# A change to a kernel

A Trainium2 kernel in raw Bass. Each change is traced through the code before it is run; then its result is given, and at the end why.

## The inputs

From the reference program:

~~~python
D_MODEL = 1024
BATCH = 1
SEQ = 256
DEPTH = 2
DEC_BATCH = 8
DEC_SEQ = 4
PAST_LEN = 2048
PAGE_SIZE = 128
D_MIX = D_MODEL
D_A = D_MIX // 4
D_B = D_MIX // 4
D_C = D_MIX // 4
D_D = D_MIX - D_A - D_B - D_C
CONV_A_W = 31
CONV_C_W = 3
CHUNK = 128
N_HEADS_B = 4
HD_B = D_B // N_HEADS_B
POOL_WINDOWS = (2, 4, 8, 16)
N_POOL_GROUPS = 4
POOL_GC = D_D // N_POOL_GROUPS
POOL_PAST = 15
D_IN = 2 * D_A + 2 * D_B + 3 * D_C + D_D
SPLIT_POINTS = (D_A, 2 * D_A, 2 * D_A + D_B, 2 * D_A + 2 * D_B, 2 * D_A + 2 * D_B + D_C,
                2 * D_A + 2 * D_B + 2 * D_C, 2 * D_A + 2 * D_B + 3 * D_C)
D_FF = (7 * D_MODEL) // 2
N_EXPERTS = 8
TOP_K = 2
MOE_BLOCK = 128
N_DENSE = (DEPTH + 1) // 2
N_MOE = DEPTH // 2
ALPHA = (2.0 * DEPTH) ** 0.25
BETA = (8.0 * DEPTH) ** -0.25
LN_EPS = 1e-5
kernel_name = "hymba_conv_gmlp_pool_deepnorm_decode"
~~~

The reference program's inputs, by name, type and shape:

~~~text
x_prompt: float32 [1, 256, 1024]
x_sample: float32 [8, 4, 1024]
state_conv_a: float32 [2, 8, 30, 256]
state_conv_c: float32 [2, 8, 2, 256]
state_pool_d: float32 [2, 8, 15, 256]
ln_in_g: float32 [1024]
ln_in_b: float32 [1024]
w_in: float32 [2, 1024, 2048]
conv_a_w: float32 [2, 31, 256]
conv_a_b: float32 [2, 256]
ln_a_g: float32 [2, 256]
ln_a_b: float32 [2, 256]
ln_v_g: float32 [2, 256]
ln_v_b: float32 [2, 256]
w_s: float32 [2, 4, 128, 128]
b_s: float32 [2, 4, 128]
conv_c_w: float32 [2, 3, 256]
w_pool: float32 [2, 4, 64, 64]
pool_scale: float32 [2, 256]
w_out: float32 [2, 1024, 1024]
ln_mix_g: float32 [2, 1024]
ln_mix_b: float32 [2, 1024]
w_ff_gate: float32 [1, 1024, 3584]
w_ff_up: float32 [1, 1024, 3584]
w_ff_down: float32 [1, 3584, 1024]
w_router: float32 [1, 1024, 8]
w_e_gate: float32 [1, 8, 1024, 3584]
w_e_up: float32 [1, 8, 1024, 3584]
w_e_down: float32 [1, 8, 3584, 1024]
ln_ffn_g: float32 [2, 1024]
ln_ffn_b: float32 [2, 1024]
~~~

## The kernel

This version passes the check below. Parts that the changes do not touch are left out, as marked.

~~~python
from contextlib import ExitStack
import numpy as np
import concourse.bass as bass
from concourse import mybir
ALU = mybir.AluOpType
ACT = mybir.ActivationFunctionType
AX_X = mybir.AxisListType.X
F32 = mybir.dt.float32
F32R = mybir.dt.float32r
I32 = mybir.dt.int32
U32 = mybir.dt.uint32
P = 128
DEPTH, D_MODEL, SEQ, DEC_BATCH, DEC_SEQ = 2, 1024, 256, 8, 4
# ... lines 14 to 26 left out
TT = 3
TC = TOKENS + 2
XW = 304
TILE_ROWS = [P, P, TOKENS - 2 * P]
# ... lines 31 to 84 left out
def build(nc, t_in, t_out):
    ctx = ExitStack()
    with ctx:
        def sb(name, shape, dt=F32):
            return ctx.enter_context(nc.sbuf_tensor(name, shape, dt))
        def sem(name):
            return ctx.enter_context(nc.semaphore(name))
# ... lines 92 to 137 left out
        r_tok = nc.alloc_sbuf_tensor_at("r_tok", [P, TT, D_MODEL], F32, offset=h_at + 2 * 4 * D_MODEL)
# ... lines 139 to 206 left out
        mix_rows = [[x_rows[:, 0, :], x_rows[:, 1, :]], [y_rows[0][:, :], y_rows[1][:, :]], [x_rows[:, 0, :], x_rows[:, 1, :]]]
        tok_rows = [x_rows[:, 0, :], x_rows[:, 1, :], r_tok[:, 2, :]]
# ... lines 209 to 241 left out
        col, at = part(ybuf, at, 8, TT)
# ... lines 243 to 246 left out
        carrier, at = part(ybuf, at, 3 * TT)
        counts, at = part(ybuf, at, N_EXPERTS)
        is_extra, at = part(ybuf, at, CAND)
        extra_rank, at = part(ybuf, at, CAND)
        picked, at = part(ybuf, at, MAX_EXTRA, CAND)
        tmp, at = part(ybuf, at, max(MAX_EXTRA, CAND) * CAND)
        tab_f, at = part(ybuf, at, 1 + MAX_EXTRA)
        assert at <= KB * TOKENS
        def const(name, dims=None):
            a, n = cst_at(name)
            v = cst[:, a:a + n]
            return v.rearrange("p (a b) -> p a b", a=dims) if dims else v
        ident = const("ident")
        before = const("before")
        ring_in = [sem(f"ring_in{i}") for i in range(SLOTS)]
        x_in = [sem("x_in0"), sem("x_in1")]
        vec_in, cst_in, par_in = sem("vec_in"), sem("cst_in"), sem("par_in")
        w_pool_in = sem("w_pool_in")
        past_a, past_c, past_d = sem("past_a"), sem("past_c"), sem("past_d")
        ones_ready, setup = sem("ones_ready"), sem("setup")
        half_in, half_hi = sem("half_in"), sem("half_hi")
        pool_set = sem("pool_set")
        ln_mean, ln_xc, ln_sq, ln_var = sem("ln_mean"), sem("ln_xc"), sem("ln_sq"), sem("ln_var")
        ln_ve, ln_rs, ln_xn, ln_out = sem("ln_ve"), sem("ln_rs"), sem("ln_xn"), sem("ln_out")
        h_scaled, h_done, sq_summed = sem("h_scaled"), sem("h_done"), sem("sq_summed")
        x_summed = sem("x_summed")
        ln_spread = sem("ln_spread")
        z_ready, z_act, z_dve = sem("z_ready"), sem("z_act"), sem("z_dve")
        z_scaled, rstd_ready = sem("z_scaled"), sem("rstd_ready")
        bias_hi, bias_lo, gate_scaled, up_scaled = sem("bias_hi"), sem("bias_lo"), sem("gate_scaled"), sem("up_scaled")
        conv_a, conv_c = sem("conv_a"), sem("conv_c")
        first_tap_a, first_tap_c = sem("first_tap_a"), sem("first_tap_c")
        side_prod, side_sum = sem("side_prod"), sem("side_sum")
        v_turned, v_tok_act = sem("v_turned"), sem("v_tok_act")
        mixed_b, b_sum, y_b = sem("mixed_b"), sem("b_sum"), sem("y_b")
        pool_sum, pooled, mapped_d, y_d = sem("pool_sum"), sem("pooled"), sem("mapped_d"), sem("y_d")
        w_out_done, ramp_done, wide_done = sem("w_out_done"), sem("ramp_done"), sem("wide_done")
        proj_ready, r_ready, r_summed = sem("proj_ready"), sem("r_ready"), sem("r_summed")
        gate_ready, up_ready, silu_done, act_done = (sem("gate_ready"), sem("up_ready"),
                                                     sem("silu_done"), sem("act_done"))
        down_chunk = sem("down_chunk")
        st_a, st_c, st_d, st_v, st_y = sem("st_a"), sem("st_c"), sem("st_d"), sem("st_v"), sem("st_y")
        router_set, bias_logits = sem("router_set"), sem("bias_logits")
        logits_ready, logits_out, logits_turned = sem("logits_ready"), sem("logits_out"), sem("logits_turned")
        r_turned, tok_stats, mix_var, mix_rstd = sem("r_turned"), sem("tok_stats"), sem("mix_var"), sem("mix_rstd")
        mean_rstd_ready, tok_full, x_full = sem("mean_rstd_ready"), sem("tok_full"), sem("x_full")
        gb_in, rows_scaled, top_diff = sem("gb_in"), sem("rows_scaled"), sem("top_diff")
        h_tok_hi_done, h_tok_lo_done = sem("h_tok_hi_done"), sem("h_tok_lo_done")
        pad_ready, r_start = sem("pad_ready"), sem("r_start")
        counts_out = sem("counts_out")
        rows_staged, rows_out, row_sums = sem("rows_staged"), sem("rows_out"), sem("row_sums")
        row_num_set = sem("row_num_set")
        y_out, y_rows_out, token_row_ready = sem("y_out"), sem("y_rows_out"), sem("token_row_ready")
        y_rows_free = sem("y_rows_free")
        mix_rows_in = [sem(f"mix_rows_in{t}") for t in range(TT)]
        rows_mixed, y_turned, y_even, y_odd = sem("rows_mixed"), sem("y_turned"), sem("y_even"), sem("y_odd")
        less_mean_done, tok_sq, tok_var = sem("less_mean_done"), sem("tok_sq"), sem("tok_var")
        tok_rstd, tok_normed = sem("tok_rstd"), sem("tok_normed")
        slot_row_ready, x_rows_in = sem("slot_row_ready"), sem("x_rows_in")
        route, tanh_done, chosen_ready, pos_ready = (sem("route"), sem("tanh_done"),
                                                    sem("chosen_ready"), sem("pos_ready"))
        table_ready = sem("table_ready")
        chunk_done = sem("chunk_done")
        act_hi_done, act_lo_done = sem("act_hi_done"), sem("act_lo_done")
        in_hi_done, in_lo_done = sem("in_hi_done"), sem("in_lo_done")
        prods, summed_s = sem("prods"), sem("summed_s")
        pair_v, pair_v_sq, pair_a, pair_a_sq = sem("pair_v"), sem("pair_v_sq"), sem("pair_a"), sem("pair_a_sq")
        hi_done, lo_done = sem("hi_done"), sem("lo_done")
        sel_rows = sem("sel_rows")
        sel_ready, sel_w_ready, gathered = sem("sel_ready"), sem("sel_w_ready"), sem("gathered")
        x_hi_done, x_lo_done = sem("x_hi_done"), sem("x_lo_done")
        sel_turned, scat_ready = sem("sel_turned"), sem("scat_ready")
        e_silu, e_act, a_turned = sem("e_silu"), sem("e_act"), sem("a_turned")
        a_hi_done, a_lo_done = sem("a_hi_done"), sem("a_lo_done")
        y_lo_done, y_hi_done, scattered, added = (sem("y_lo_done"), sem("y_hi_done"), sem("scattered"),
                                            sem("added"))
        def prompt_of(ext, b, past):
            return ext[:, b, past:past + SEQ]
        def samples_of(ext, b, past, lo, hi):
            return ext[:, b, past + SEQ:].rearrange("p (s l) -> p s l", s=DEC_BATCH)[:, :, lo:hi]
        def sample_cols(v):
            return v[:, SEQ:TOKENS].rearrange("p (s l) -> p s l", s=DEC_BATCH)
        Y_ORDER = [6, 7, 4, 5, 2, 3, 0, 1]
        OUT_CHUNKS = [k // FPC for k in Y_ORDER[::FPC]]
        stream, whole = [], []
        proj_uses = 0
        for layer in range(DEPTH):
            for j, c in enumerate(Z_CHUNKS):
                stream.append((t_in["w_in"][layer, 0, c], z_ready, 16 * layer + FPC * (j + 1)))
            for j, c in enumerate(OUT_CHUNKS):
                whole.append(len(stream))
                done = (w_out_done, 3 * layer + j + 1) if j < 3 else (proj_ready, KB * (proj_uses + 1))
                stream.append((t_in["w_out"][layer, c, 0], *done))
            proj_uses += 1
            if layer == 0:
                for g in range(GROUPS):
                    stream.append((t_in["w_ff_gate"][0, 0, g], gate_ready, FPC * (g + 1)))
                    stream.append((t_in["w_ff_up"][0, 0, g], up_ready, FPC * (g + 1)))
                for g in range(GROUPS):
                    done = (down_chunk, FPC * (g + 1)) if g < GROUPS - 1 else (proj_ready, 8 * proj_uses + 8)
                    stream.append((t_in["w_ff_down"][0, g, 0], *done))
                proj_uses += 1
        START = len(stream)
        DENSE_AT = len(Z_CHUNKS) + KB // FPC
        DOWN_AT = DENSE_AT + 2 * GROUPS
        split = [c for c in range(START) if c not in whole]
        CUT0 = len(split)
        def cut_no(c):
            return c - sum(w < c for w in whole)
        item_chunks = []
        for g in range(E_GROUPS + 1):
            if g < E_GROUPS:
                item_chunks += [("gate", g, 0), ("gate", g, 1), ("up", g, 0), ("up", g, 1)]
            if g:
                item_chunks += [("down", g - 1, 0), ("down", g - 1, 1)]
        item_place = {c: p for p, c in enumerate(item_chunks)}
        def arrived(eng, c):
            eng.wait_ge(ring_in[c % SLOTS], 16 * (c // SLOTS + 1))
        def item_arrived(eng, i, p):
            c = START + p
            eng.wait_ge(ring_in[c % SLOTS], i * (16 * CPI // SLOTS) + 16 * (c // SLOTS + 1))
        def before_split(p):
            return [(kind, g) for g in range(E_GROUPS) for kind, at in (
                ("silu", item_place["up", g, 1] + 2),
                ("act", item_place["up", g, 1] + 3),
                ("parts", item_place["gate", g + 1, 1] + 3 if g + 1 < E_GROUPS else CPI - 1),
            ) if min(at, CPI) == p]
        SCATTER_BANKS = [6, 7, 1, 2, 3, 0]
# ... lines 375 to 381 stand in the diff
        D_ORDER = [0, 6, 7, 4, 5, 2, 3, 1]
        DEFERRED_BIAS = [vec_at("ln_in_b"), vec_at("ln_mix_b", 0), vec_at("ln_ffn_b", 0)]
        MEAN_BANK = {n: 7 if n[0] == "a" else 6 for n in LNS}
        TURNS = [(t, half) for half in range(2) for t in range(TT)]
        TURN_BANKS = [[2, 3, 0], [6, 4, 5]]
        block = ctx.enter_context(nc.Block())
        @block.sync
        def _(sp):
            xt = t_in["x_t"].rearrange("(k p) t -> p k t", p=P)
            for half in range(2):
                sp.dma_start(h[:, 4 * half:4 * half + 4, :], xt[:, 4 * half:4 * half + 4, :]).then_inc(x_in[half], 16)
            sp.dma_start(vec[:, :], t_in["vec"]).then_inc(vec_in, 16)
            for c, (src, _, _) in enumerate(stream):
                if c == 2:
                    sp.dma_start(cst[:, :], t_in["cst"]).then_inc(cst_in, 16)
                if c >= SLOTS and c - SLOTS in whole:
                    sp.wait_ge(stream[c - SLOTS][1], stream[c - SLOTS][2])
                elif c >= SLOTS:
                    sp.wait_ge(lo_done, cut_no(c - SLOTS) + 1)
                if c == 0:
                    sp.dma_start(ring[0][:, 0:CH // 2], src[:, 0:CH // 2]).then_inc(half_in, 16)
                    sp.dma_start(ring[0][:, CH // 2:CH], src[:, CH // 2:CH]).then_inc(ring_in[0], 16)
                    continue
                sp.dma_start(ring[c % SLOTS][:, :], src).then_inc(ring_in[c % SLOTS], 16)
            names = {"gate": "w_e_gate", "up": "w_e_up", "down": "w_e_down"}
            held = [p for p in range(SLOTS) if START + p - SLOTS in whole]
            sp.wait_ge(lo_done, CUT0)
            def load_item(i, expert):
                for p, (kind, g, half) in enumerate(item_chunks):
                    c = START + p
                    if p in held:
                        sp.wait_ge(stream[c - SLOTS][1], stream[c - SLOTS][2])
                    sp.wait_ge(lo_done, i * CPI + CUT0 + p - SLOTS + 1)
                    w = t_in[names[kind]][0]
                    if kind == "down":
                        src = w[bass.ds(expert, 1), 2 * g + half, 0]
                    else:
                        src = w[bass.ds(expert, 1), half, g]
                    sp.dma_start(ring[c % SLOTS][:, :], src.rearrange("e p n -> p (e n)")).then_inc(ring_in[c % SLOTS], 16)
            with sp.Fori(0, N_EXPERTS) as i:
                load_item(i, i)
            sp.wait_ge(table_ready, 1)
            n_items = sp.value_load(table[0:1, 0:1], min_val=N_EXPERTS, max_val=N_EXPERTS + MAX_EXTRA)
            with sp.If(n_items > N_EXPERTS):
                with sp.Fori(N_EXPERTS, n_items) as i:
                    expert = sp.value_load(table[0:1, bass.ds(i - (N_EXPERTS - 1), 1)],
                                           min_val=0, max_val=N_EXPERTS - 1)
                    load_item(i, expert)
            y_to = t_out["y_t"].rearrange("(k p) t -> p k t", p=P)
            for q in range(4):
                sp.wait_ge(y_even, q + 1)
# ... lines 433 to 436 left out
        def _(pe):
# ... lines 438 to 441 left out
            def token_sums(x):
                for t in range(TT):
                    rows = TILE_ROWS[t]
# ... lines 445 to 447 left out
            def ln_sums(name, x, sq, ready):
                n, nb = LNS.index(name), LN_BLOCKS[name]
                summed = name in SUMMED
                if summed:
                    use = SUMMED.index(name)
                    pe.wait_ge(r_summed, (KB - 1) * (use + 1))
                    mm(bank[MEAN_BANK[name]][:, 0:TOKENS], ones[:, :], r_sums[use], start=True, stop=False)
                left = [D_ORDER[7]] if name[:3] == "mix" else list(range(KB // 2, KB))
# ... lines 456 to 468 left out
                pe.wait_ge(sq_summed, (KB - 1) * (DEFERRED.index(name) + 1))
# ... lines 470 to 474 left out
                for t in range(TT):
                    rows = TILE_ROWS[t]
# ... lines 477 to 480 left out
            def pair_sums(name, x, sq, pair, pair_sq, use):
                n = LNS.index(name)
# ... lines 483 to 491 left out
                for t in range(TT):
                    rows = TILE_ROWS[t]
# ... lines 494 to 542 left out
            def z_first(layer, c0, norm):
# ... lines 544 to 551 left out
                pe.wait_ge(bias_lo, DEFERRED.index("ffn0") + 1)
# ... lines 553 to 583 left out
            def mixer(layer, c0, norm):
# ... lines 585 to 620 left out
                for b in range(MB):
                    for t in range(TT):
                        rows = TILE_ROWS[t]
# ... lines 624 to 670 left out
                norm = ln_sums(f"mix{layer}", r, sq_l, lambda b: pe.wait_ge(r_ready, 2 * KB * layer + KB))
                next(norm)
                return c1 + KB // FPC, norm
            def dense(c0, norm):
                first = [(which, f) for which in range(2) for f in range(FPC)]
                pe.wait_ge(lo_done, cut_no(c0) + 2)
                pe.wait_ge(bias_lo, DEFERRED.index("mix0") + 1)
# ... lines 678 to 730 left out
            def turn_rows(half):
                pe.wait_ge(r_ready, 2 * KB + (5 if half else KB))
                for t in range(TT):
                    rows = TILE_ROWS[t]
# ... lines 735 to 822 left out
            def item(i, e, x_from, after, x_next=None, tabled=False):
                n_scat = i if after == "one" else N_EXPERTS - 1
                def hidden(kind, g):
                    out = bank[2 * (g % 2) + (kind == "up")][:, 0:GC]
                    for half in range(2):
                        p = item_place[kind, g, half]
                        pe.wait_ge(lo_done, i * CPI + CUT0 + p + 1)
                        if kind == "gate" and g == 0 and after == "one":
                            pe.wait_ge(x_lo_done, x_from + half + 1)
                        for k in range(KB // 2):
                            kk = half * (KB // 2) + k
                            if kind == "gate" and g == 0 and after != "one" and kk % 2 == 0:
# ... lines 835 to 856 left out
                if not tabled:
                    pe.wait_ge(added, (n_scat + 1) * PARTS)
                hidden("gate", 0)
                if not tabled:
                    pe.wait_ge(sel_w_ready, i + 1)
                    for t in range(TT):
                        rows = TILE_ROWS[t]
# ... lines 864 to 867 left out
                for g in range(1, E_GROUPS):
# ... lines 869 to 871 left out
                    if g == 3 and after == "pair":
# ... lines 873 to 879 left out
                if after == "pair":
# ... lines 881 to 883 left out
                if after == "pair":
# ... lines 885 to 888 left out
                if after != "one":
# ... lines 890 to 892 left out
                for q in range(2):
                    for n, (t, half) in enumerate(SCATTERED):
                        rows = TILE_ROWS[t]
# ... lines 896 to 905 left out
            for j in range(PAIRS - 1):
                item(2 * j, 0, 4 * j, "hold", tabled=True)
                item(2 * j + 1, 1, 4 * j, "pair", j + 1, tabled=True)
            item(N_EXPERTS - 2, 0, 4 * (PAIRS - 1), "hold")
# ... lines 910 to 913 left out
            for t in range(TT):
                rows = TILE_ROWS[t]
                pe.wait_ge(tok_normed, t + 1)
                for k in range(KB):
                    last = nc.tensor.transpose(bank[k][:, t * P:t * P + rows], r_tok[0:rows, t, k * P:(k + 1) * P],
# ... lines 919 to 922 left out
        def _(act):
# ... lines 924 to 961 left out
            def finish(name, g, bias):
                for b in range(KB):
                    act.wait_ge(h_scaled, KB * DEFERRED.index(name) + b + 1)
# ... lines 965 to 1103 left out
            def row_full(t, half):
                rows = TILE_ROWS[t]
                A(tok_rows[t][0:rows, half * 512:(half + 1) * 512], bank[TURN_BANKS[half][t]][0:rows, :], ACT.Identity,
                  scale=rstd_tok[0:rows, t:t + 1], bias=less_mean_rstd[0:rows, t:t + 1]).then_inc(tok_full, 1)
            def row_hi(t, half):
                rows = TILE_ROWS[t]
# ... lines 1110 to 1144 left out
            A(col[:, 2, :], col[:, 2, :], ACT.Tanh, scale=0.5).then_inc(tanh_done, 1)
# ... lines 1146 to 1152 left out
            def item(i, e, after, x_next=None, n_items=None, tabled=False, held=False):
# ... lines 1154 to 1170 left out
                if after == "pair":
# ... lines 1172 to 1180 left out
                if after == "pair":
                    pair_hi(x_next, 2)
                    pair_hi(x_next, 3)
                if tabled:
# ... lines 1185 to 1187 left out
                act.wait_ge(rows_mixed, 6 if e else 4)
# ... lines 1189 to 1196 left out
            for j in range(PAIRS - 1):
                item(2 * j, 0, "hold", tabled=True, held=j > 0)
                item(2 * j + 1, 1, "pair", j + 1, tabled=True, held=True)
            item(N_EXPERTS - 2, 0, "hold", held=True)
# ... lines 1201 to 1204 left out
            for t in range(TT):
                rows = TILE_ROWS[t]
                act.wait_ge(less_mean_done, n_items * TT + t + 1)
                A(ring[t][0:rows, 0:D_MODEL], r_tok[0:rows, t, :], ACT.Square, bias=less_mean[0:rows, t:t + 1],
# ... lines 1209 to 1214 left out
        def _(dve):
# ... lines 1216 to 1223 left out
            def ln_centre(name, x):
                dve.wait_ge(ln_mean, LNS.index(name) + 1)
# ... lines 1226 to 1234 left out
            def bias_parts(bias):
                n = DEFERRED_BIAS.index(bias)
# ... lines 1237 to 1244 left out
            def centre_and_lo(name, x, g):
                dve.wait_ge(ln_mean, LNS.index(name) + 1)
# ... lines 1247 to 1251 left out
            def keep_rstd(name):
                dve.wait_ge(ln_spread, LNS.index(name) + 1)
                V.tensor_copy(rstd_bc[:, 0:TOKENS], bank[7][:, 0:TOKENS]).then_inc(rstd_ready, 1)
                dve.wait_ge(rstd_ready, DEFERRED.index(name) + 1)
# ... lines 1256 to 1258 left out
            def sum_squares(name):
                at = LN_AT[name]
                for b in range(1, KB):
                    dve.wait_ge(ln_sq, at + b + 1)
                    if b > 1:
                        dve.wait_ge(sq_summed, (KB - 1) * DEFERRED.index(name) + b - 1)
# ... lines 1265 to 1268 left out
            def ln_variance(name):
                n = LNS.index(name)
# ... lines 1271 to 1273 left out
                rows = TILE_ROWS[2]
                V.tensor_scalar(var_tok[0:rows, 2:3], bank[7][0:rows, 4:5], per, LN_EPS, ALU.mult,
                                ALU.add).then_inc(ln_ve, 1)
            def ln_scale(name, x):
                dve.wait_ge(ln_spread, LNS.index(name) + 1)
                for b in range(LN_BLOCKS[name]):
                    V.tensor_tensor(x[:, b, :], x[:, b, :], bank[7][:, 0:TOKENS], ALU.mult).then_inc(ln_xn, 1)
            def residual(use, before, order=range(KB), summed=None):
                dve.wait_ge(h_done, KB * (DEFERRED.index(before) + 1))
# ... lines 1283 to 1502 left out
            dve.wait_ge(ln_rs, LNS.index("mix0") + 1)
# ... lines 1504 to 1558 left out
            dve.wait_ge(ln_rs, LNS.index("ffn0") + 1)
# ... lines 1560 to 1569 left out
            for half in (1, 0):
                for t in range(TT):
                    rows = TILE_ROWS[t]
# ... lines 1573 to 1575 left out
            for t in range(TT):
                rows = TILE_ROWS[t]
# ... lines 1578 to 1589 left out
            def row_part(n):
                t, half = TURNS[n]
                rows, columns = slice(0, TILE_ROWS[t]), slice(half * 512, (half + 1) * 512)
                return tok_rows[t][rows, columns], (rows, t, columns)
            def tokens_low(*turns):
                for n in turns:
# ... lines 1596 to 1599 left out
                    to = h_tok_lo[at] if t < 2 else h_tok_hi[TILE_ROWS[2]:2 * TILE_ROWS[2], t, columns]
# ... lines 1601 to 1626 left out
            V.tensor_tensor(col[:, 2, :], top_value[:, :, 1], top_value[:, :, 0], ALU.subtract).then_inc(top_diff, 1)
# ... lines 1628 to 1634 left out
            few = TILE_ROWS[2]
            step(V.tensor_copy(item_pos[few:2 * few, 2, 0:2], item_pos[0:few, 2, 0:2]))
            def select(sel_at, *columns):
                for e, column in enumerate(columns):
                    for t in range(TT):
                        rows = TILE_ROWS[t]
# ... lines 1641 to 1645 left out
            def select_half(p, e):
                column = 2 * p + e
                for t in range(TT):
                    rows = TILE_ROWS[t]
# ... lines 1650 to 1661 left out
            def extra_items():
                def scale_rows(t):
                    rows = TILE_ROWS[t]
                    V.tensor_tensor(r_tok[0:rows, t, :], tok_rows[t][0:rows, :], y_rows[0][0:rows, :],
                                    ALU.mult).then_inc(rows_scaled, 1)
                def shift_rows(t):
                    rows = TILE_ROWS[t]
                    dve.wait_ge(rows_scaled, t + 1)
                    V.tensor_tensor(r_tok[0:rows, t, :], r_tok[0:rows, t, :], y_rows[1][0:rows, :],
                                    ALU.add).then_inc(rows_staged, 1)
                def start_rows(t):
                    rows = TILE_ROWS[t]
                    dve.wait_ge(rows_out, 16 + 16 * TT)
                    V.tensor_scalar(r_tok[0:rows, t, :], r_tok[0:rows, t, :], ALPHA, None, ALU.mult).then_inc(r_start, 1)
                dve.wait_ge(tanh_done, 1)
                step(V.tensor_scalar(col[:, 4, :], col[:, 2, :], -0.5, 0.5, ALU.mult, ALU.add))
                yield
                step(V.tensor_scalar(col[:, 5, :], col[:, 2, :], 0.5, 0.5, ALU.mult, ALU.add))
                yield
                yield
                step(V.tensor_tensor(item_g, hot1, over_experts(col[:, 4, :]), ALU.mult))
                yield
                step(V.tensor_tensor(hot2, hot2, over_experts(col[:, 5, :]), ALU.mult))
# ... lines 1685 to 1729 left out
                step(V.tensor_tensor(prod, picked[:, :, :],
                                     const("cand_expert").unsqueeze(1).broadcast_to([P, MAX_EXTRA, CAND]), ALU.mult))
                yield
                step(V.tensor_reduce(tab_f[:, 1:1 + MAX_EXTRA], prod, AX_X, ALU.add))
                yield
                step(V.tensor_reduce(tab_f[:, 0:1], is_extra[:, :], AX_X, ALU.add))
                yield
                step(V.tensor_scalar(tab_f[:, 0:1], tab_f[:, 0:1], float(N_EXPERTS), None, ALU.add))
                yield
                V.tensor_copy(table[0:1, :], tab_f[0:1, :]).then_inc(table_ready, 1)
                yield
                step(V.tensor_scalar(key[:, :, :], rank8, float(N_EXPERTS - TABLED), None, ALU.is_gt))
                yield
                step(V.scalar_tensor_tensor(out=logit[:, :, :], in0=item_p, scalar=float(W), in1=key[:, :, :],
                                            op0=ALU.is_lt, op1=ALU.mult))
                yield
                step(V.tensor_scalar(key[:, :, :], rank8, -float(W), float(TT * P + W * N_EXPERTS - TOKENS),
                                     ALU.mult, ALU.add))
                yield
                step(V.tensor_tensor(key[:, :, :], key[:, :, :], item_p, ALU.add))
                yield
                step(V.tensor_tensor(key[:, :, :], key[:, :, :], logit[:, :, :], ALU.mult))
                yield
                for which, at in ((hot1, 6), (chosen[:, :, :], 7)):
                    step(V.tensor_tensor(logit[:, :, :], key[:, :, :], which, ALU.mult))
                    yield
                    step(V.tensor_reduce(col[:, at, :], logit[:, :, :], AX_X, ALU.add))
                    yield
                step(V.tensor_tensor(col[:, 7, :], col[:, 7, :], col[:, 6, :], ALU.subtract))
                yield
                V.tensor_scalar(token_row[:, :, :], col[:, 6:8, :], float(TOKENS), None, ALU.add).then_inc(token_row_ready, 1)
                for t in range(TT):
                    yield
                    yield
                    start_rows(t)
            def pair_lo(p, q):
                dve.wait_ge(x_hi_done, 4 * p + q + 1)
                V.tensor_tensor(xs_lo[:, :, 2 * q:2 * q + 2, :],
                                bank[2 + q % 2][:, :].rearrange("p (k e n) -> p e k n", k=2, e=2),
                                xs_hi[:, :, 2 * q:2 * q + 2, :].bitcast(F32), ALU.subtract).then_inc(x_lo_done, 1)
            def tokens_parts(n, half):
                dve.wait_ge(x_full, 4 + 2 * (n - N_EXPERTS) + half + 1)
                full = gate_e[:, half, :].rearrange("p (k n) -> p k n", k=4)
                V.tensor_copy(xs_hi[:, 1, 4 * half:4 * half + 4, :], full).then_inc(x_hi_done, 1)
                dve.wait_ge(x_hi_done, 4 * PAIRS + 2 * (n - N_EXPERTS) + half + 1)
                V.tensor_tensor(xs_lo[:, 1, 4 * half:4 * half + 4, :], full,
                                xs_hi[:, 1, 4 * half:4 * half + 4, :].bitcast(F32), ALU.subtract).then_inc(x_lo_done, 1)
            for q in range(4):
                dve.wait_ge(x_full, q + 1)
                full = gate_e[:, q % 2, :].rearrange("p (k e n) -> p e k n", k=2, e=2)
                V.tensor_copy(xs_hi[:, :, 2 * q:2 * q + 2, :], full).then_inc(x_hi_done, 1)
# ... lines 1781 to 1797 stand in the diff
                    for t in range(TT):
                        rows = TILE_ROWS[t]
                        last = V.tensor_scalar(sel_w[0:rows, t, :], const("slot")[0:rows, :],
                                               item_pos[0:rows, t, bass.ds(i, 1)], item_gate[0:rows, t, bass.ds(i, 1)],
                                               ALU.is_equal, ALU.mult)
                    last.then_inc(sel_w_ready, 1)
                for p in range(CPI + 1):
                    for kind, g in before_split(p):
                        if kind == "act":
                            dve.wait_ge(e_silu, i * E_GROUPS + g + 1)
                            dve.wait_ge(chunk_done, i * CPI + SPLIT + item_place["up", g, 1] + 1)
                            V.tensor_tensor(gate_e[:, g % 2, :], gate_e[:, g % 2, :], bank[2 * (g % 2) + 1][:, :],
                                            ALU.mult).then_inc(e_act, 1)
                            if g == 0 and not tabled:
                                dve.wait_ge(sel_turned, i + 1)
                                V.tensor_scalar(scat[e][:, :], bank[7][:, 0:TOKENS], 0.0, None, ALU.is_gt)
                                V.tensor_reduce(slot_gate[:, e:e + 1], bank[7][:, 0:TOKENS], AX_X, ALU.max).then_inc(scat_ready, 1)
                            if g == 3 and after == "pair":
                                dve.wait_ge(row_sums, x_next)
                                V.tensor_scalar(slot_row[:, :], bank[7][:, 300:304:2], float(TOKENS), None,
                                                ALU.add).then_inc(slot_row_ready, 1)
                            if g == 3 and after == "one":
                                select(i - (N_EXPERTS - 2), bass.ds(i + 1, 1))
                        if kind == "parts":
                            dve.wait_ge(a_hi_done, i * E_GROUPS + g + 1)
                            V.tensor_tensor(a_lo[g % 2], bank[6][:, :].rearrange("p (f n) -> p f n", f=GB),
                                            a_hi[g % 2].bitcast(F32), ALU.subtract).then_inc(a_lo_done, 1)
                    if CUT_AHEAD <= p < CPI:
                        dve.wait_ge(hi_done, i * CPI + CUT0 + p + 1)
                        V.tensor_tensor(w_lo[(CUT0 + p) % SPLIT][:, :], ring[(START + p) % SLOTS][:, :],
# ... lines 1828 to 1836 stand in the diff
                    pair_lo(x_next, 0)
                    pair_lo(x_next, 1)
                def cut_next():
                    for p in range(CUT_AHEAD):
                        dve.wait_ge(hi_done, i * CPI + CPI + CUT0 + p + 1)
                        V.tensor_tensor(w_lo[(CUT0 + p) % SPLIT][:, :], ring[(START + p) % SLOTS][:, :],
                                        w_hi[(CUT0 + p) % SPLIT][:, :].bitcast(F32), ALU.subtract).then_inc(lo_done, 1)
                if n_items is None:
                    cut_next()
                if after == "pair":
                    pair_lo(x_next, 2)
                    pair_lo(x_next, 3)
                if tabled:
                    return
                for half in range(2):
                    dve.wait_ge(y_hi_done, i * 2 + half + 1)
                    V.scalar_tensor_tensor(out=y_lo[e][:, 4 * half:4 * half + 4, :],
                                           in0=bank[4 + half][:, :].rearrange("p (k n) -> p k n", k=4),
                                           scalar=slot_gate[:, e:e + 1],
                                           in1=y_hi[e][:, 4 * half:4 * half + 4, :].bitcast(F32), op0=ALU.mult,
                                           op1=ALU.subtract).then_inc(y_lo_done, 1)
                if after == "hold":
                    return
                dve.wait_ge(rows_mixed, 6)
                for n, (t, half) in enumerate(SCATTERED):
                    rows = TILE_ROWS[t]
                    dve.wait_ge(scattered, n_scat * PARTS + n + 1)
                    V.memset(carrier[:, n:n + 1], 0.0)
                    row_half = r_tok[0:rows, t, 512 * half:512 * half + 512]
                    V.tensor_tensor_reduce(out=row_half, in0=bank[SCATTER_BANKS[n]][0:rows, :], in1=row_half, scale=1.0,
                                           scalar=0.0, op0=ALU.add, op1=ALU.add,
                                           accum_out=row_sum[0:rows, 2 * t + half:2 * t + half + 1]).then_inc(added, 1)
                    if half:
                        dve.wait_ge(added, (n_scat + 1) * PARTS + n + 1)
                        V.memset(carrier[:, 2 * TT + t:2 * TT + t + 1], 0.0)
                        V.tensor_tensor_reduce(out=halves[0:rows, t, :], in0=row_sum[0:rows, 2 * t:2 * t + 2],
                                               in1=minus_half[0:rows, 0:2], scale=2.0 / D_MODEL, scalar=0.0, op0=ALU.mult,
                                               op1=ALU.add, accum_out=less_mean[0:rows, t:t + 1]).then_inc(less_mean_done, 1)
                V.memset(scat[0][:, :].bitcast(F32), 0.0)
                with dve.If(i < n_items - 1):
                    cut_next()
                    tokens_parts(i + 1, 0)
                    tokens_parts(i + 1, 1)
            V.tensor_copy(row_num[:, :, :], const("row_no").unsqueeze(2).broadcast_to([P, TT, 2])).then_inc(row_num_set, 1)
            beside = extra_items()
            for j in range(PAIRS - 1):
                item(2 * j, 0, "hold", beside=beside, tabled=True)
                item(2 * j + 1, 1, "pair", j + 1, beside=beside, tabled=True)
            for _ in beside:
                pass
            item(N_EXPERTS - 2, 0, "hold")
            dve.wait_ge(table_ready, 1)
# ... lines 1889 to 1891 left out
            def spread_of(t):
                rows = TILE_ROWS[t]
# ... lines 1894 to 1896 left out
            def norm_rows(t):
                rows = TILE_ROWS[t]
                dve.wait_ge(tok_rstd, t + 1)
                V.tensor_scalar(r_tok[0:rows, t, :], r_tok[0:rows, t, :], less_mean[0:rows, t:t + 1],
# ... lines 1901 to 1912 left out
        def _(pool):
            G = nc.gpsimd
            def layer_norm_root(name):
                n = LNS.index(name)
                pool.wait_ge(ln_ve, n + 1)
                G.tensor_tensor(rstd_tok[:, :], var_tok[:, :], minus_half[:, :], ALU.pow).then_inc(ln_rs, 1)
            G.memset(w_pool[:, :, :, :], 0.0).then_inc(pool_set, 1)
            pool.wait_ge(pool_set, 1)
            arrived(pool, 0)
            G.tensor_copy(w_hi[0][:, CH // 2:CH], ring[0][:, CH // 2:CH]).then_inc(hi_done, 1)
            def load_past(layer):
                for ext, past, src, done in ((ext_a, PAST_A, "past_a", past_a), (ext_c, PAST_C, "past_c", past_c),
                                             (ext_d, POOL_PAST, "past_d", past_d)):
                    for b in range(MB):
                        v = samples_of(ext, b, past, 0, past)
                        s = t_in[src][layer, b * P:(b + 1) * P]
                        for half in range(2):
                            lo = 4 * half
                            G.dma_start(v[:, lo:lo + 4, :], s[:, lo:lo + 4, :]).then_inc(done, 16)
# ... lines 1932 to 1934 left out
            for layer in range(DEPTH):
                for half in range(2):
                    lo = 64 * half
                    G.dma_start(w_pool[lo:lo + 64, layer, :, lo:lo + 64],
                                t_in["w_pool"][layer].rearrange("(b two) c d -> two c b d", two=2)[half]).then_inc(w_pool_in, 16)
            pool.wait_ge(par_in, PARAMS * 16)
            for layer in range(DEPTH):
                G.affine_select(out=ws_t[:, layer, :, :], in_=ws_t[:, layer, :, :], compare_op=ALU.is_ge, fill=0.0,
                                base=0, pattern=[[0, HEADS], [1, CHUNK]], channel_multiplier=-1)
            w4 = ws_s[:, :, :, :].rearrange("p l h i -> p (l h) i")
            G.affine_select(out=w4, in_=w4, compare_op=ALU.is_ge, fill=0.0, base=0,
# ... lines 1946 to 1948 left out
            G.affine_select(out=w5, in_=w5, compare_op=ALU.is_ge, fill=0.0, base=0,
                            pattern=[[0, DEPTH * HEADS], [-DEC_SEQ, DEC_BATCH], [0, DEC_SEQ]],
                            channel_multiplier=1).then_inc(setup, 1)
            def store_rows(layer, ext, past, name, done):
                for b in range(MB):
                    G.dma_start(t_out[name + "_p"][layer, b * P:(b + 1) * P], ext[:, b, SEQ:SEQ + past]).then_inc(done, 16)
                    G.dma_start(t_out[name + "_s"][layer, b * P:(b + 1) * P],
                                samples_of(ext, b, past, DEC_SEQ, DEC_SEQ + past)).then_inc(done, 16)
            for layer in range(DEPTH):
# ... lines 1958 to 1965 left out
                for b in range(MB):
                    G.dma_start(t_out["v_p"][layer, b * P:(b + 1) * P], vn[:, b, SEQ - CHUNK:SEQ]).then_inc(st_v, 16)
                    G.dma_start(t_out["v_s"][layer, b * P:(b + 1) * P], vn[:, b, SEQ:TOKENS]).then_inc(st_v, 16)
                for n in range(1, SIDE_TAPS):
                    for b in range(MB):
                        pool.wait_ge(side_prod, MB * SIDE_TAPS * layer + MB * n + b + 1)
                        if n > 1:
                            pool.wait_ge(side_sum, MB * (SIDE_TAPS - 1) * layer + MB * (n - 2) + b + 1)
                        G.tensor_tensor(acc_p[:, b, :], acc_p[:, b, :], tap_prod[n % 2][b], ALU.add).then_inc(side_sum, 1)
                pool.wait_ge(past_c, 64 * (layer + 1))
                pool.wait_ge(z_dve, 6 * layer + 4)
                store_rows(layer, ext_c, PAST_C, "conv_c", st_c)
                layer_norm_root(f"a{layer}")
                if layer + 1 < DEPTH:
                    layer_norm_root(f"mix{layer}")
                if layer + 1 < DEPTH:
                    for s in (st_a, st_c, st_d):
                        pool.wait_ge(s, 64 * (layer + 1))
                    pool.wait_ge(z_dve, 6 * (layer + 1))
                    load_past(layer + 1)
                if layer + 1 == DEPTH:
                    for s in (st_a, st_c, st_d, st_v):
                        pool.wait_ge(s, 64 * DEPTH)
                    for n in range(2):
                        G.dma_start(y_rows[n][:, :], t_in["mix_gb"][n]).then_inc(gb_in, 16)
                    pool.wait_ge(r_turned, 1)
                    for v in (h_tok_hi, h_tok_lo):
                        G.memset(v[:, 2, :].bitcast(F32), 0.0).then_inc(pad_ready, 1)
                    pool.wait_ge(mix_var, 1)
                    G.tensor_tensor(rstd_tok[:, :], var_tok[:, :], minus_half[:, :], ALU.pow).then_inc(mix_rstd, 1)
                    pool.wait_ge(pad_ready, 2)
                    pool.wait_ge(gb_in, 32)
                    pool.wait_ge(pad_ready, 2)
                    G.dma_start(token_rows[TOKENS:TT * P, :], h_tok_lo[TILE_ROWS[2]:P, 2, :].bitcast(F32)).then_inc(rows_out, 16)
                    for t in range(TT):
                        rows = TILE_ROWS[t]
                        pool.wait_ge(rows_staged, t + 1)
                        G.dma_start(token_rows[t * P:t * P + rows, :], r_tok[0:rows, t, :]).then_inc(rows_out, 16)
                    pool.sem_inc(y_rows_free, 2)
                    pool.wait_ge(rows_out, 16 + 16 * TT)
                    def fetch(out, at, done, n=TT * P):
                        G.indirect_dma_start(out=out, out_offset=None, in_=token_rows[0:n, :],
                                             in_offset=bass.IndirectOffsetOnAxis(at, 0)).then_inc(done, 16)
                    for i in range(TABLED):
                        if i % 2:
                            pair = i // 2 + 1
                            pool.wait_ge(slot_row_ready, pair)
                            for e in range(2):
                                fetch(x_rows[:, e, :], slot_row[:, e:e + 1], x_rows_in)
                        pool.wait_ge(y_out, 2 * (i + 1))
                        at = TT * P + i * W
                        G.dma_start(token_rows[at:at + W, :], y_rows[i % 2][:, :]).then_inc(y_rows_out, 16)
                        pool.wait_ge(y_rows_out, 16 * (i + 1))
# ... lines 2019 to 2031 stand in the diff
                rows = TILE_ROWS[t]
                pool.wait_ge(tok_var, t + 1)
                G.tensor_tensor(rstd_tok[0:rows, t:t + 1], var_tok[0:rows, t:t + 1], minus_half[0:rows, t:t + 1],
                                ALU.pow).then_inc(tok_rstd, 1)
            for s in (st_a, st_c, st_d, st_v):
                pool.wait_ge(s, 64 * DEPTH)
PARAMS = 3 * DEPTH + 1
_OUTS = {"y_t": (D_MODEL, TOKENS), "conv_a_p": (DEPTH, MB * P, PAST_A), "conv_a_s": (DEPTH, MB * P, DEC_BATCH, PAST_A),
         "conv_c_p": (DEPTH, MB * P, PAST_C), "conv_c_s": (DEPTH, MB * P, DEC_BATCH, PAST_C),
         "pool_d_p": (DEPTH, MB * P, POOL_PAST), "pool_d_s": (DEPTH, MB * P, DEC_BATCH, POOL_PAST),
         "v_p": (DEPTH, MB * P, CHUNK), "v_s": (DEPTH, MB * P, N_SAMPLE)}
def blocks(w, rows, cols):
    lead, (r, c) = w.shape[:-2], w.shape[-2:]
    n = len(lead)
    w = w.reshape(*lead, r // rows, rows // P, P, c // cols, cols)
    w = w.transpose(*range(n), n, n + 3, n + 2, n + 1, n + 4)
    return w.reshape(*lead, r // rows, c // cols, P, CH)
def constants():
    c = {}
    c["ident"] = np.eye(P)
    c["before"] = np.triu(np.ones((P, P)), 1)
    window = np.array([2, 4, 8, 16]).repeat(64).reshape(MB, P).T
    pos = np.concatenate([np.arange(SEQ), np.full(N_SAMPLE, SEQ)])
    c["inv_count"] = 1.0 / np.minimum(pos[None, None, :] + 1.0, window[:, :, None])
    c["slot"] = np.tile(np.arange(W), (P, 1))
    c["rank8"] = np.tile(N_EXPERTS - np.arange(N_EXPERTS), (P, 1))
    valid = np.stack([np.arange(P) < n for n in TILE_ROWS], 1)
    c["expert_no"] = np.where(valid[:, :, None], np.arange(N_EXPERTS)[None, None, :], -1)
    c["upper"] = (np.arange(P) >= 64)[:, None]
    c["extra_no"] = np.tile(np.arange(MAX_EXTRA), (P, 1))
    c["earlier"] = np.tile(np.tril(np.ones((CAND, CAND)), -1).reshape(-1), (P, 1))
    c["cand_expert"] = np.tile(np.arange(CAND) % N_EXPERTS, (P, 1))
    c["row_no"] = np.where(valid, np.arange(P)[:, None] + P * np.arange(TT)[None, :] - TOKENS, 0)
    return np.concatenate([c[n].reshape(P, size) for n, size in CST], axis=1).astype(np.float32)
def kernel(**inputs):
    import concourse.bacc as _bacc
    from concourse.bass_utils import run_bass_kernel_spmd as _run
    x = {k: np.asarray(v) for k, v in inputs.items()}
    arrays = {"cst": constants()}
    rows = np.concatenate([x["x_prompt"].reshape(SEQ, D_MODEL), x["x_sample"].reshape(N_SAMPLE, D_MODEL)])
    arrays["x_t"] = rows.T
    vecs = [x["ln_in_g"].reshape(-1, P), x["ln_in_b"].reshape(-1, P)]
    for layer in range(DEPTH):
        vecs += [x[name][layer].reshape(-1, P) for name, _ in VEC]
    arrays["vec"] = np.concatenate(vecs).T
    for name, src in (("past_a", "state_conv_a"), ("past_c", "state_conv_c"), ("past_d", "state_pool_d")):
        arrays[name] = x[src].transpose(0, 3, 1, 2)
    arrays["mix_gb"] = np.stack([np.tile(x[name][1], (P, 1)) for name in ("ln_mix_g", "ln_mix_b")])
    arrays["ws_t"] = x["w_s"].transpose(0, 1, 3, 2)
    arrays["ws_s"] = np.tile(x["w_s"][:, :, :DEC_SEQ, :DEC_SEQ].transpose(0, 1, 3, 2), (1, 1, DEC_BATCH, DEC_BATCH))
    bias = np.concatenate([x["b_s"], x["b_s"], np.tile(x["b_s"][:, :, :DEC_SEQ], (1, 1, DEC_BATCH))], axis=2)
# ... lines 2083 to 2108 left out
~~~

## The check

Each version is built for the chip and then run in the instruction-level simulator with its race detector on. The run must end, and the outputs must be finite and agree with the reference within bounds. A version can fail by a data race, a semaphore race, a deadlock, NaN or inf, wrong values, a read of memory that it has not written, or a refusal by the build. The simulator fills memory that was never written with NaN and refuses most reads of bytes that still belong to an earlier tile. The race detector takes semaphore waits and drains, with what follows from them, as order. Queue order serves between TensorE's matmuls and transposes, except in the row-tile case below; on another engine it does not order a compute instruction's write after an earlier compute instruction's read, whatever the distance. It also counts as data races, when nothing orders them, two engines on one PSUM bank and 32-partition quadrant, reads included; two matmuls from different row tiles of one tiling mode into one bank and quadrant; and two Pool instructions in which different Q7 cores both read or both write the same 16 partitions, the cores being counted from each operand's start partition. A wait on an engine's compute instruction covers its earlier compute instructions. Most reads of SBUF or PSUM bytes last written under another tensor's name are refused, padding included.

## Change 1, to the kernel above

~~~diff
--- before.py
+++ after.py
@@ -375,7 +375,6 @@
         SCATTERED = [(0, 0), (1, 0), (0, 1), (1, 1), (2, 0), (2, 1)]
         PARTS = len(SCATTERED)
         CUT_AHEAD = 2
-        MIX_AT = [13, 15, 18, 21, 29, 31]
         SELECT_AT = [11, 12]
         def in_cuts(stage):
             return KB * ["in", "mix0", "ffn0"].index(stage)
@@ -1781,17 +1780,6 @@
                 dve.wait_ge(x_hi_done, q + 1)
                 V.tensor_tensor(xs_lo[:, :, 2 * q:2 * q + 2, :], full, xs_hi[:, :, 2 * q:2 * q + 2, :].bitcast(F32),
                                 ALU.subtract).then_inc(x_lo_done, 1)
-            def mix(n):
-                t, c = n // 2, n % 2
-                rows = TILE_ROWS[t]
-                dve.wait_ge(mix_rows_in[t], 32)
-                if n:
-                    dve.wait_ge(rows_mixed, n)
-                else:
-                    dve.wait_ge(r_start, TT)
-                V.scalar_tensor_tensor(out=r_tok[0:rows, t, :], in0=mix_rows[t][c][0:rows, :],
-                                       scalar=col[0:rows, 4 + c, t:t + 1], in1=r_tok[0:rows, t, :], op0=ALU.mult,
-                                       op1=ALU.add).then_inc(rows_mixed, 1)
             def item(i, e, after, x_next=None, n_items=None, beside=iter(()), tabled=False):
                 n_scat = i if after == "one" else N_EXPERTS - 1
                 if not tabled:
@@ -1828,9 +1816,6 @@
                                         w_hi[(CUT0 + p) % SPLIT][:, :].bitcast(F32), ALU.subtract).then_inc(lo_done, 1)
                         if after == "pair" and p in SELECT_AT:
                             select_half(x_next, SELECT_AT.index(p))
-                        if after == "hold" and not tabled:
-                            if p in MIX_AT:
-                                mix(MIX_AT.index(p))
                         if tabled and (i == 0 or p % 2):
                             next(beside, None)
                 if after == "pair":
@@ -2019,13 +2004,28 @@
                         pool.sem_inc(y_rows_free, 1)
                     pool.wait_ge(token_row_ready, 1)
                     pool.wait_ge(gathered, 4 * PAIRS)
+                    def mix(n):
+                        t, c = n // 2, n % 2
+                        rows = TILE_ROWS[t]
+                        pool.wait_ge(mix_rows_in[t], 32)
+                        if n:
+                            pool.wait_ge(rows_mixed, n)
+                        else:
+                            pool.wait_ge(r_start, TT)
+                        G.scalar_tensor_tensor(out=r_tok[0:rows, t, :], in0=mix_rows[t][c][0:rows, :],
+                                               scalar=col[0:rows, 4 + c, t:t + 1], in1=r_tok[0:rows, t, :], op0=ALU.mult,
+                                               op1=ALU.add).then_inc(rows_mixed, 1)
                     for t in range(TT):
                         if t == 2:
+                            mix(0)
+                            mix(1)
                             pool.wait_ge(rows_mixed, 2)
                         rows = TILE_ROWS[t]
                         for c in range(2):
                             fetch(mix_rows[t][c][0:rows, :], token_row[0:rows, c, t:t + 1], mix_rows_in[t],
                                   TT * P + TABLED * W)
+                    for n in range(2, 2 * TT):
+                        mix(n)
                 if layer + 1 < DEPTH:
                     layer_norm_root(f"ffn{layer}")
             for t in range(TT):
~~~

### Trace

1. The hunks in order. Hunk 1 deletes `MIX_AT = [13, 15, 18, 21, 29, 31]`. Hunk 2 deletes the Vector-engine function `mix(n)` with its waits on `mix_rows_in[t]`, `rows_mixed` and `r_start`. Hunk 3 deletes its call sites in `item` for `after == "hold" and not tabled`. Hunk 4 defines `mix(n)` on Pool with `G.scalar_tensor_tensor`, calls `mix(0)`, `mix(1)` before the third pair of fetches, and `mix(2)` to `mix(5)` after it. Buffers touched are `r_tok`, `x_rows`, `y_rows` and `col`; no PSUM bank or allocation changes.

2. Names. Is anything left dangling? `MIX_AT` was used only in the removed hunk among printed lines. The new function uses `mix_rows`, `col`, `r_tok`, `rows_mixed`, `r_start`, all made in the outer scope or already used from it. The `rows` assigned inside `mix` is local, so the loop's own `rows` is untouched, and it is set after the calls anyway.

3. Operands. `mix_rows[t][c]` is a view of `x_rows` or `y_rows`, which are indirect-DMA destinations. The Trainium skill on PSUM says DMA cannot reach PSUM and GpSimd cannot either, so these must be in SBUF. `r_tok` comes from `alloc_sbuf_tensor_at`. `col` is a part of `ybuf`, which DVE writes and `token_row`, the offsets of Pool's fetches, is computed from; its allocation line is left out, but it is cut with `part(ybuf, ...)` under `assert at <= KB * TOKENS`, a size far beyond the 16 KiB PSUM partition (8 × 288 × 4 = 9,216 bytes would in fact fit). That size argument is wrong; the space of `ybuf` is not shown. However, its name and the many small tables suggest SBUF, and nothing printed contradicts it.

4. Is the instruction itself legal on Pool? It multiplies by a per-partition `[rows, 1]` fp32 scalar and adds a second fp32 tensor. The Trainium skill lists `TENSOR_TENSOR`, `memset`, copy and others on GPSIMD, but does not say whether the three-operand form is accepted. No printed line closes this; a refusal remains possible. The start partitions are all 0 and the dtypes all fp32.

5. First trip, n=0: t=0, c=0, 128 rows. Pool has issued `fetch` for t=0 (two DMAs into `x_rows[:, 0]`, `x_rows[:, 1]`, each 16) and t=1 (two into `y_rows`). `pool.wait_ge(mix_rows_in[0], 32)` is met only when both t=0 DMAs have fully landed, since each adds 16 to a semaphore used only for that t. `pool.wait_ge(r_start, TT)` needs 3, given by the three `start_rows`.

6. Who writes the inputs before? `start_rows(t)` scales `r_tok[0:rows, t, :]` by ALPHA after `rows_out` reaches 64, and its increments follow the `step` writes of `col[:, 4, :]` and `col[:, 5, :]` on DVE. A wait on an engine's compute instruction covers its earlier compute instructions, so both `col` columns and `r_tok` are ordered before `mix(0)` across engines. Later mixes follow the same queue and the chain of `rows_mixed` waits.

7. n=1: `rows_mixed` ≥ 1, so the read of `r_tok[:, 0]` follows `mix(0)`'s write. The Trainium skill on GPSIMD warns that consecutive Pool instructions are no barrier between Q7 cores; here the explicit semaphore wait stands in, and start partition 0 gives each core the same 16 partitions.

8. Then `pool.wait_ge(rows_mixed, 2)` and `fetch` into `x_rows` for t=2. Both readers of the old `x_rows` rows have completed, so the overwrite is ordered. Middle trip n=2: t=1, waits `mix_rows_in[1]` ≥ 32 and `rows_mixed` ≥ 2. Last trip n=5: t=2, 32 rows, waits `mix_rows_in[2]` ≥ 32 and `rows_mixed` ≥ 5. Six increments in all, from one engine, each waited before the next: no semaphore race.

9. Can a cycle form? Pool waits `r_start` 3, which DVE issues inside `extra_items`, and `for _ in beside: pass` empties that generator before `item(N_EXPERTS - 2, 0, "hold")`. `start_rows` needs only `rows_out`, whose DMAs Pool issues far earlier; `token_row_ready` is issued by DVE before them. `gathered` was awaited at the same place before. ACT's `act.wait_ge(rows_mixed, 6 if e else 4)` and DVE's `dve.wait_ge(rows_mixed, 6)` now depend on Pool, which before its mixes waits on nothing that stands behind these waits. No cycle.

10. The removed DVE waits: did anything lean on them? The `r_tok` accumulation stands after `dve.wait_ge(rows_mixed, 6)`, and the sixth increment covers all Pool mixes and their DMA waits. This guards write-after-read and write-after-write on `r_tok`.

11. A subtler loss: formerly mix 5 stood at p=31 of item 6, before later `lo_done` increments, which PE awaits before the final down chunks. Everything after those, such as ACT's `y_hi` and DVE's `y_lo[0]` writes, was ordered after all six mixes. Now item 6 guarantees only four, through ACT's wait and `y_hi_done`. Could `y_hi[0]` or `y_lo[0]` lie over `x_rows`, still read by mixes 4 and 5? The views are left out. Each is 8 × 128 fp32, 4 KiB, as is each `y_rows[n]`. The threshold 4 is exactly when `y_rows` is free, and 6 for e=1 is exactly when `x_rows` is free, which fits e=0 over `y_rows` and e=1 over `x_rows`. The printed lines show no overlap that breaks this.

12. Other writers of the read bytes. `col` columns 4 and 5 are not rewritten in the printed code after `extra_items`; `carrier`, at a different part of `ybuf`, is memset after the wait for 6. `tokens_parts` writes `xs_hi`, `xs_lo`, also after it. Mixes may also run earlier than before, but `r_start` 3 comes from the last writes of `extra_items`.

13. End of kernel: Pool's `tok_var` loop follows the mixes; `tok_var` depends on work after `rows_mixed` 6, so the order on the queue agrees. Values: same product and sum in fp32, same order over c, so the result is unchanged to rounding.

14. Weighing: no printed line yields a race, hang or wrong value. The riskiest access is Pool's late read of `x_rows` in mixes 4 and 5 beside item 6's `y` writes. What remains is first that overlay, then Pool's acceptance of the instruction. The forecast is a pass.

Verdict before the run: it passes the check (chance of passing: 68 in 100).

### Result

The version was refused by the build.

~~~text
ValueError: I-14570: Engine Pool is invalid for TensorScalarPtr instruction. Must be DVE. A scalar_tensor_tensor runs only on the Vector engine (DVE), and the compiler refuses the program. Use nc.vector.scalar_tensor_tensor
  line 2096, in kernel: build(nc, t_in, t_out)
  line 1897, in build: @block.gpsimd
  line 2020, in _: mix(0)
  line 2015, in mix: G.scalar_tensor_tensor(out=r_tok[0:rows, t, :], in0=mix_rows[t][c][0:rows, :],
~~~

## Trying a fix

The message refuses the instruction that `G.scalar_tensor_tensor` builds, TensorScalarPtr, on Pool: it must be on DVE. Line 2020 is the call `mix(0)`, line 2015 the instruction inside `mix`. Hunk 4 of the change turned `V.scalar_tensor_tensor` into the `G` form; step 4 left this possibility open. No other printed Pool line uses it.

A repair that keeps the mixing on Pool has to supply the same product and sum there. `G.tensor_tensor` already runs there in `side_sum` and `layer_norm_root`, so the repair multiplies `mix_rows[t][c]` in place by the broadcast `col` value, then adds into `r_tok`. A `tensor_scalar` with that `[rows, 1]` operand would likely become the refused TensorScalarPtr again. The add reads the product, so it needs a wait. A separate semaphore keeps the `rows_mixed` thresholds 2, 4 and 6 true.

~~~diff
--- before.py
+++ after.py
@@ -299,4 +299,5 @@
         y_out, y_rows_out, token_row_ready = sem("y_out"), sem("y_rows_out"), sem("token_row_ready")
         y_rows_free = sem("y_rows_free")
+        rows_weighted = sem("rows_weighted")
         mix_rows_in = [sem(f"mix_rows_in{t}") for t in range(TT)]
         rows_mixed, y_turned, y_even, y_odd = sem("rows_mixed"), sem("y_turned"), sem("y_even"), sem("y_odd")
@@ -2013,7 +2014,10 @@
                         else:
                             pool.wait_ge(r_start, TT)
-                        G.scalar_tensor_tensor(out=r_tok[0:rows, t, :], in0=mix_rows[t][c][0:rows, :],
-                                               scalar=col[0:rows, 4 + c, t:t + 1], in1=r_tok[0:rows, t, :], op0=ALU.mult,
-                                               op1=ALU.add).then_inc(rows_mixed, 1)
+                        G.tensor_tensor(mix_rows[t][c][0:rows, :], mix_rows[t][c][0:rows, :],
+                                        col[0:rows, 4 + c, t:t + 1].broadcast_to([rows, D_MODEL]),
+                                        ALU.mult).then_inc(rows_weighted, 1)
+                        pool.wait_ge(rows_weighted, n + 1)
+                        G.tensor_tensor(r_tok[0:rows, t, :], r_tok[0:rows, t, :], mix_rows[t][c][0:rows, :],
+                                        ALU.add).then_inc(rows_mixed, 1)
                     for t in range(TT):
                         if t == 2:
~~~

Both new instructions are of a form Pool already runs, and six products and six sums alternate under waits. The product's in-place write follows the landed fetches and precedes the refetch at `rows_mixed` 2. New risks are the broadcast view, one more semaphore, and `x_rows` now written by mixes 4 and 5 beside item 6. The overlay that step 11 left open could also show. A pass is more likely than not. Chance of passing: 79 in 100.

The patched version passed the check.

The run confirms that Pool takes the two `G.tensor_tensor` forms, the broadcast operand included; it was not run on a chip. The patch cures the fault for the check and keeps the mixing on Pool. It gives up the single instruction and overwrites the fetched rows. The message does not bear out the guess that a `tensor_scalar` with such an operand "would likely become the refused TensorScalarPtr again": the rule that it gives is for scalar_tensor_tensor.

## Why change 1 failed

The rule that decides the case comes from the message: a scalar_tensor_tensor runs only on the Vector engine. In the kernel before the change the same arithmetic was legal because it stood on the `dve` queue. The build stops at the first such call, so waits, buffers and values of the failing version are never tested.

On a chip. The build refuses this version, so no program exists and nothing reaches a chip.

The trace in hindsight. Step 4 met the deciding place and asked the right question: "Is the instruction itself legal on Pool?" It left the question open, "a refusal remains possible", and step 14 ranked it below an overlay that had no printed evidence and forecast a pass. The diff gave a pointer: the removed call was `V.scalar_tensor_tensor`, and every printed Pool elementwise call outside the change is `G.tensor_tensor`, `G.tensor_copy`, `G.memset` or `G.affine_select`. That is not a proof, but it should have outweighed the overlay.

Step 8's "each waited before the next" holds: the first five increments are waited on Pool, and the sixth is waited by `dve.wait_ge(rows_mixed, 6)` and by ACT. Step 3's claim that `ybuf` is "far beyond the 16 KiB PSUM partition" is false, as the step itself then says, since 9,216 bytes fit; it has no bearing on the refusal. The ordering argument of steps 5 to 11 was not tested by the refused build; the patched version, with the `mix` calls at the same places, passed.

To carry over. When an instruction moves to another engine, settle first whether that engine accepts that instruction at all: scalar_tensor_tensor is refused on Pool, while a tensor_tensor product with the scalar broadcast, a semaphore wait and a tensor_tensor add are accepted there.
